# A change to a kernel

A Trainium2 kernel in raw Bass. Each change is traced through the code before it is run; then its result is given, and at the end why.

## The inputs

From the reference program:

~~~python
D_MODEL = 1024
BATCH = 1
SEQ = 256
DEPTH = 2
DEC_BATCH = 8
DEC_SEQ = 8
PAST_LEN = 2048
PAGE_SIZE = 128
N_EVEN = (DEPTH + 1) // 2
N_ODD = DEPTH // 2
N_MLA_HEADS = 8
Q_LORA = 256
KV_LORA = 256
D_NOPE = 64
D_ROPE = 32
D_V = 64
ROPE_BASE = 10000.0
MLA_SCALE = (D_NOPE + D_ROPE) ** -0.5
SWA_GROUPS = ((128, 1), (512, 4), (2048, 16))
N_SWA_GROUPS = 3
SWA_HEADS_PER_GROUP = 4
N_SWA_HEADS = N_SWA_GROUPS * SWA_HEADS_PER_GROUP
SWA_HEAD_DIM = 128
SWA_SCALE = SWA_HEAD_DIM ** -0.5
N_BUCKETS = 32
MAX_DISTANCE = 2048
IN_ATTN = Q_LORA + KV_LORA + D_ROPE + 3 * N_SWA_HEADS * SWA_HEAD_DIM
OUT_ATTN = N_MLA_HEADS * D_V + SWA_HEADS_PER_GROUP * SWA_HEAD_DIM
D_CONV = D_MODEL
CONV_WIDTH = 3
N_MEM = 256
N_MEM_HEADS = 4
MEM_HEAD_DIM = D_MODEL // N_MEM_HEADS
MEM_SCALE = MEM_HEAD_DIM ** -0.5
N_KEYS = 128
N_EXPERTS = N_KEYS * N_KEYS
N_PEER_HEADS = 8
D_KEY = 256
D_KEY_HALF = D_KEY // 2
TOPK = 16
PEER_BLOCK = 128
Q_BLOCK = 128
LN_EPS = 1e-5
~~~

The reference program's inputs, by name, type and shape:

~~~text
x_prompt: float32 [1, 256, 1024]
x_sample: float32 [8, 8, 1024]
cache_mla: float32 [1, 160, 128, 288]
page_table: int32 [8, 16]
cache_swa_w128: float32 [1, 8, 128, 2, 4, 128]
cache_swa_w512: float32 [1, 8, 512, 2, 4, 128]
cache_swa_w2048: float32 [1, 8, 2048, 2, 4, 128]
state_conv: float32 [1, 8, 2, 1024]
cache_mem_kv: float32 [2, 8, 256, 2, 4, 256]
mem_prompt: float32 [1, 256, 1024]
attn_w_in: float32 [1, 1024, 5152]
mla_q_norm: float32 [1, 256]
mla_kv_norm: float32 [1, 256]
mla_w_uq: float32 [1, 256, 768]
mla_w_uk: float32 [1, 256, 8, 64]
mla_w_uv: float32 [1, 256, 8, 64]
attn_w_out: float32 [1, 1024, 1024]
rel_bias: float32 [32, 12]
conv_w_in: float32 [1, 1024, 3072]
conv_w: float32 [1, 3, 1024]
conv_w_out: float32 [1, 1024, 1024]
mem_wq: float32 [2, 1024, 1024]
mem_wk: float32 [2, 1024, 1024]
mem_wv: float32 [2, 1024, 1024]
mem_wo: float32 [2, 1024, 1024]
ln_mix_g: float32 [2, 1024]
ln_mix_b: float32 [2, 1024]
ln_mem_g: float32 [2, 1024]
ln_mem_b: float32 [2, 1024]
ln_ffn_g: float32 [2, 1024]
ln_ffn_b: float32 [2, 1024]
peer_wq: float32 [2, 1024, 2048]
peer_subkeys: float32 [2, 8, 2, 128, 128]
peer_u: float32 [2, 16384, 1024]
peer_v: float32 [2, 16384, 1024]
~~~

## The kernel

This version passes the check below. Parts that the changes do not touch are left out, as marked.

~~~python
import math
import numpy as np
import concourse.bass as bass
from concourse import mybir
from contextlib import ExitStack, contextmanager
F32 = mybir.dt.float32
I32 = mybir.dt.int32
U32 = mybir.dt.uint32
ALU = mybir.AluOpType
ACT = mybir.ActivationFunctionType
AX = mybir.AxisListType.X
ds = bass.ds
STAGES = []
P = 128
D = 1024
KC = D // P
SEQ = 256
DEC_B, DEC_S = 8, 8
T = SEQ + DEC_B * DEC_S
TILES = [(0, 128), (128, 128), (256, 64)]
PROMPT_TILES = TILES[:2]
DEPTH = 2
# ... lines 23 to 25 left out
Q_LORA = KV_LORA = 256
NOPE, ROPE, D_V = 64, 32, 64
MLA_H = 8
MLA_SCALE = (NOPE + ROPE) ** -0.5
MLA_ROW = KV_LORA + ROPE
PAGE_ROW = KV_LORA + MLA_ROW
PAGE_PARTS = 12
# ... lines 33 to 35 left out
SWA_GROUPS = ((128, 1), (512, 4), (2048, 16))
# ... lines 37 to 40 left out
N_MEM, MEM_H, MEM_D = 256, 4, 256
# ... lines 42 to 60 left out
def wait(eng, sem, n):
    if not isinstance(n, int) or n > 0:
        eng.wait_ge(sem, n)
class Chain:
    def __init__(self, eng, sem, start=0):
        self.eng, self.sem, self.n, self.start = eng, sem, 0, start
# ... lines 67 to 70 left out
class Kernel:
    def __init__(self, nc, ctx, io):
        self.nc, self.ctx, self.io = nc, ctx, io
        self.copied = ctx.enter_context(nc.semaphore("swa_copied"))
        self.by_dist_stored = ctx.enter_context(nc.semaphore("by_dist_stored"))
        self.bias_spread = ctx.enter_context(nc.semaphore("bias_spread"))
        self.bias_tabled = ctx.enter_context(nc.semaphore("bias_tabled"))
        self.window_stored = ctx.enter_context(nc.semaphore("window_stored"))
        self.mem_keys_landed = [ctx.enter_context(nc.semaphore(f"mem_keys_landed{n}")) for n in range(4)]
        self.mem_values_landed = [ctx.enter_context(nc.semaphore(f"mem_values_landed{n}")) for n in range(4)]
        self.first_landed = ctx.enter_context(nc.semaphore("first_landed"))
        self.query_landed = ctx.enter_context(nc.semaphore("query_landed"))
        self.table_landed = ctx.enter_context(nc.semaphore("table_landed"))
        self.queries_zeroed, self.n_zeroed = ctx.enter_context(nc.semaphore("queries_zeroed")), 0
        self.final_landed, self.final_var, self.final_root, self.final_normed, self.final_stored = [
            ctx.enter_context(nc.semaphore(f"final_{n}")) for n in ("landed", "var", "root", "normed", "stored")]
        self.wq_landed = [ctx.enter_context(nc.semaphore(f"wq_landed{n}")) for n in range(4)]
        self.pages_early = ctx.enter_context(nc.semaphore("pages_early"))
        self.pages_later = ctx.enter_context(nc.semaphore("pages_later"))
        self.bias_landed = ctx.enter_context(nc.semaphore("bias_landed"))
# ... lines 91 to 96 stand in the diff
        self.held, self.bank, self.blocks, self.bank_size = [], 0, 0, 36
        names = [f"rows_landed{g}" for g in range(GATHERING)]
        self.gathered = {n: ctx.enter_context(nc.semaphore(n)) for n in names}
        self.first_sem = max(s.num for s in self.gathered.values()) + 1
        self.ps = ctx.enter_context(nc.psum_tensor("ps", [P, 8, 512], F32))
# ... lines 102 to 104 left out
        self.xT = self.sb(ctx, "xT", [P, KC, T])
        self.first_weights = self.h[:, :, :].rearrange("p i d -> p (i d)")[:, 0:KC * 272].rearrange("p (c n) -> p c n", c=KC)
    def sb(self, ctx, name, shape, dt=F32, side="left"):
        return ctx.enter_context(self.nc.sbuf_tensor(name, shape, dt, side=side))
    def plan_copies(self):
        io, pieces, zero_rows = self.io, [], []
# ... lines 111 to 123 left out
    def copy_some(self, eng, n):
        for _ in range(min(n, len(self.copies) - self.n_copied)):
            dst, src = self.copies[self.n_copied]
            eng.dma_start(dst, src).then_inc(self.copied, 16)
            self.n_copied += 1
    def store_zero_rows(self, eng):
        for dst, src in self.zero_rows:
            eng.dma_start(dst, src).then_inc(self.copied, 16)
    def sem(self, name):
        num = self.first_sem + self.bank * self.bank_size + len(self.held)
        assert len(self.held) < self.bank_size
        self.held.append(self.nc.alloc_semaphore(name=name, num=num))
        return self.held[-1]
    @contextmanager
    def block(self):
        STAGES.append(self.held[0].name if self.held else "-")
        if self.blocks >= 2:
            first = self.first_sem + (self.bank + 1) % 3 * self.bank_size
            self.nc.sync.sem_clear(range(first, first + self.bank_size))
# ... lines 143 to 146 left out
        self.held, self.bank, self.blocks = [], (self.bank + 1) % 3, self.blocks + 1
def start_stage(k):
    nc, io = k.nc, k.io
    with ExitStack() as ctx:
# ... lines 151 to 154 left out
        jobs = []
# ... lines 156 to 180 left out
        def _(act):
            for n, (_, rows, dst, t0, half) in enumerate(jobs):
                act.wait_ge(turned, n + 1)
                bank = k.ps[:, n % 2, :].rearrange("p (j t) -> p j t", j=4)
                act.activation(dst[:, half * 4:half * 4 + 4, t0:t0 + rows], bank[:, :, 0:rows],
                               ACT.Copy).then_inc(bank_free, 1)
def gemm_stage(k, name, jobs, beside=None, copies=(), slots=2, ahead=None, room=None, first_slot=0, behind=None):
    nc = k.nc
    with ExitStack() as ctx:
        ring = k.sb(ctx, name + "_w", [P, slots, KC * 512]) if room is None else room
        landed = [k.sem(f"{name}_w_landed{s}") for s in range(slots)]
# ... lines 192 to 229 left out
        def _(pe):
            for kind, aT, w, chunk, out, pairs, base in plan():
                kc = aT.shape[1]
                def product(i):
# ... lines 234 to 306 left out
    def __init__(self, k, ctx, name, slots, tile=None, first_slot=0):
        self.k, self.slots, self.ahead, self.first_slot = k, slots, 0, first_slot
        self.tile = k.sb(ctx, name + "_w", [P, slots, KC * 512]) if tile is None else tile
# ... lines 310 to 313 left out
        src = w[:, (2 * i + n % 2) * chunk:(2 * i + n % 2 + 1) * chunk].rearrange("(c p) n -> p c n", p=P)
# ... lines 315 to 317 left out
    def load_ahead(self, sp, job, free=None):
        self.k.n_ahead += 16
        self.next_ahead = self.k.n_ahead
        kept, self.first_slot = self.first_slot, self.first_slot if free is None else self.next_slot
# ... lines 322 to 330 left out
def joined_stage(k, name, ring, out_job, norm, mid=(), last=(), turn_at=0, memT=None, copies=(), zeros_behind=None, head=None, beside=None, next_job=None, rest=None, beside_loads=None):
    nc = k.nc
    gain_src, shift_src = norm
    units = [(job, i) for job in ([out_job] if out_job else []) + list(mid) + list(last)
             for i in range(job[2].shape[1] // job[3] // 2)]
# ... lines 336 to 338 left out
    with ExitStack() as ctx:
# ... lines 340 to 343 left out
        NR = ring.slots
        w_landed = [k.sem(f"{name}_w_landed{s}") for s in range(NR)]
        chunk_done, bank_free = k.sem(name + "_chunk_done"), k.sem(name + "_bank_free")
        landed, mem_landed = k.sem(name + "_landed"), k.sem(name + "_mem_landed")
# ... lines 348 to 360 left out
        first = 1 if head is not None else 2 if ring.ahead else 0
# ... lines 362 to 562 left out
    def __init__(self, k, job, banks, landed, due, regions):
        self.k, self.regions, self.banks, self.landed, self.due = k, regions, banks, landed, due
        _, self.aT, self.w, self.chunk, _ = job
        self.pieces = {}
        for s, region, c0, n in regions:
            for i in range(n):
                self.pieces[s, c0 + i] = region[:, i * self.chunk:(i + 1) * self.chunk]
# ... lines 570 to 574 left out
    def place(self, name):
        if self.landed[1] is None:
            self.landed[1] = self.k.sem(name + "_second_landed")
        self.tile_done, self.tile_taken = self.k.sem(name + "_tile_done"), self.k.sem(name + "_tile_taken")
# ... lines 579 to 593 left out
    def take(self, dve, s, i):
        dve.wait_ge(self.tile_done, 2 * s + i + 1)
        x = self.k.x[:, i, s * self.chunk:(s + 1) * self.chunk]
        dve.scalar_tensor_tensor(out=x, in0=x, scalar=ALPHA, in1=self.k.ps[:, self.banks[i], :],
                                 op0=ALU.mult, op1=ALU.add).then_inc(self.tile_taken, 1)
# ... lines 599 to 601 left out
        t0, rows = TILES[2]
# ... lines 603 to 608 left out
        rows = TILES[2][1]
# ... lines 610 to 615 left out
    def __init__(self, k, layer, front, ring, out_job, norm):
        self.k, self.ring, self.norm, self.done = k, ring, norm, len(TILES) * layer
        _, self.aT, _, self.chunk, _ = out_job
        rows = front[:, 4 * D:6 * D]
        self.gain, self.shift = rows[:, 0:D], rows[:, D:2 * D]
    def place(self, ctx, name):
        k = self.k
        self.stats = k.sb(ctx, name + "_norm_stats", [P, 3, 2, 6])
        self.mv = k.sb(ctx, name + "_norm_mean_var", [P, 3, 2])
        self.rstd = k.sb(ctx, name + "_norm_rstd", [P, 3])
        self.tile_done = k.sem(name + "_tile_done")
        self.turned, self.taken = k.sem(name + "_norm_turned"), k.sem(name + "_taken")
    def load(self, sp):
        for dst, src in zip((self.gain, self.shift), self.norm):
            sp.dma_start(dst, bass.AP(src.tensor, src.offset, [[0, P], [1, D]])).then_inc(self.k.final_landed, 16)
    def product(self, pe, i):
        k, (t0, rows) = self.k, TILES[i]
        for s in range(2):
            if i == 0:
                pe.wait_ge(k.w_ahead[s], self.ring.ahead)
            for c in range(KC):
                mm = pe.matmul(k.ps[:, 4 * s + i, :], self.aT[:, c, t0:t0 + rows], self.ring.view(s, KC, self.chunk)[:, c, :],
                               start=c == 0, stop=c == KC - 1)
        mm.then_inc(self.tile_done, 1)
    def product_of_halves(self, pe, i):
        k, (t0, rows) = self.k, TILES[i]
# ... lines 642 to 647 left out
        k, rows = self.k, TILES[i][1]
        pe.wait_ge(k.final_normed, self.done + i + 1)
        for half in range(2):
# ... lines 651 to 658 left out
        k, rows = self.k, TILES[i][1]
# ... lines 660 to 662 left out
        k, (t0, rows) = self.k, TILES[i]
        for half in range(2):
# ... lines 665 to 669 left out
        k, rows = self.k, TILES[2][1]
# ... lines 671 to 675 left out
        k, rows = self.k, TILES[i][1]
# ... lines 677 to 687 left out
        for half in range(2):
# ... lines 689 to 701 left out
    def __init__(self, k, front, g, b, y):
        self.k, self.y, self.sources, self.done = k, y, (g, b), len(TILES) * DEPTH
        rows = front[:, 4 * D:]
        self.gain, self.shift = rows[:, 0:D], rows[:, D:2 * D]
        self.stats = rows[:, 2 * D:2 * D + 36].rearrange("p (i h n) -> p i h n", i=3, h=2)
        self.mv = rows[:, 2 * D + 36:2 * D + 42].rearrange("p (i n) -> p i n", i=3)
        self.rstd = rows[:, 2 * D + 42:2 * D + 45]
    def load(self, sp):
        for n, src in enumerate(self.sources):
            sp.dma_start((self.gain, self.shift)[n], bass.AP(src.tensor, src.offset, [[0, P], [1, D]])).then_inc(self.k.final_landed, 16)
    def vector(self, dve, link, i):
        k, rows = self.k, TILES[i][1]
        x, stats, mv, rstd = k.x[0:rows, i, :], self.stats[0:rows, i], self.mv[0:rows, i], self.rstd[0:rows, i:i + 1]
        link(dve.scalar_tensor_tensor(out=x, in0=x, scalar=ALPHA, in1=k.h[0:rows, i, :], op0=ALU.mult, op1=ALU.add))
        for half in range(2):
# ... lines 717 to 727 left out
        k, rows = self.k, TILES[i][1]
        act.wait_ge(k.final_var, self.done + i + 1)
        act.activation(self.rstd[0:rows, i:i + 1], self.rstd[0:rows, i:i + 1], ACT.Sqrt).then_inc(k.final_root, 1)
    def store(self, sp, i):
        k, rows = self.k, TILES[i][1]
        sp.wait_ge(k.final_normed, self.done + i + 1)
        sp.dma_start(self.y[i], k.x[0:rows, i, :]).then_inc(k.final_stored, 16)
# ... lines 735 to 753 left out
def attend_prompt(k, name, units, cols, scale, mask_scales, beside=None, room=None):
# ... lines 755 to 767 left out
        o_ready, o_taken = k.sem(name + "_o_ready"), k.sem(name + "_o_taken")
        block = ctx.enter_context(k.block())
        U = len(units)
# ... lines 771 to 825 left out
                dve.scalar_tensor_tensor(out=dst, in0=src, scalar=mask_scales, in1=units[u]["bias"],
                                         op0=ALU.mult, op1=ALU.add).then_inc(s_read, 1) \
# ... lines 828 to 839 left out
            def take(u):
                dve.wait_ge(o_ready, u + 1)
                for b, dst in enumerate(units[u]["outs"]):
                    last = dve.tensor_copy(dst, k.ps[:, 6 + u % 2, b * P:(b + 1) * P])
                last.then_inc(o_taken, 1)
# ... lines 845 to 872 left out
    def __init__(self, k, qT):
        self.k, self.qT, self.heads = k, qT, qT.shape[1]
        flat = k.h[:, :, :].rearrange("p i d -> p (i d)")[:, 0:DEC_B * self.heads * PAD]
        self.tile = flat.rearrange("p (u a q) -> p u a q", u=DEC_B, a=self.heads)
# ... lines 877 to 889 left out
        GROUPS = DEC_B // GB
# ... lines 891 to 900 left out
        o_taken, o_turned, out_done = k.sem(name + "_o_taken"), k.sem(name + "_o_turned"), k.sem(name + "_out_done")
        early = a.get("early")
# ... lines 903 to 912 left out
            def load_keys(u):
                for j in range(NPART):
                    m = u * NPART + j
                    if m < a["keys_ahead"]:
                        continue
                    wait(sp, k_used, m - KS + 1)
                    a["load_keys"](sp, u, j, m % KS).then_inc(k_landed[m % KS], 16)
# ... lines 920 to 1074 left out
    def __init__(self, k, ctx, e):
        self.k, self.e = k, e
        self.wq = k.sb(ctx, "qs_wq", [P, 2, MLA_H * (NOPE + 2 * ROPE)])
        self.wuk = k.sb(ctx, "qs_wuk", [P, 2, MLA_H * NOPE])
        self.csT = k.sb(ctx, "qs_csT", [P, 2, T])
        self.gq, self.gkv = k.sb(ctx, "lt_gq", [P, Q_LORA]), k.sb(ctx, "lt_gkv", [P, KV_LORA])
        self.cs = k.sb(ctx, "lt_cs", [P, 3, 2, 16])
    def load(self, sp):
        k, io = self.k, self.k.io
        for dst, src in ((self.gq, io["mla_q_norm"]), (self.gkv, io["mla_kv_norm"])):
# ... lines 1085 to 1094 left out
    nc, io = k.nc, k.io
# ... lines 1096 to 1107 left out
        rows = e["rows"]
# ... lines 1109 to 1174 left out
    io = k.io
# ... lines 1176 to 1192 left out
def query_stage(k, e, weights, pages, bias):
    nc, io = k.nc, k.io
    with ExitStack() as ctx:
# ... lines 1196 to 1272 left out
        def _(dve):
            dve.wait_ge(k.query_landed, weights.due)
            for g in range(2):
                dve.wait_ge(rope_made, g + 1)
                wait(dve, rope_taken, g)
                for v in range(2):
                    last = dve.tensor_tensor(out=rot[:, v, :], in0=k.ps[:, 4 + 2 * g + v, 0:T], in1=csT[:, v, :], op=ALU.mult)
# ... lines 1280 to 1294 left out
def mla_values_stage(k, e):
    nc, io = k.nc, k.io
    with ExitStack() as ctx:
        wuv = e["wuv"]
        made = k.sem("mv_made")
# ... lines 1300 to 1315 left out
class BiasByDistance:
    def __init__(self, k, ctx):
        self.k = k
        self.rows = 3 * (N_BUCKETS + 1)
        self.hot = k.sb(ctx, "bs_hot", [self.rows, N_DIST])
        self.byd = k.sb(ctx, "bs_by_dist", [3 * SWA_H, N_DIST])
        self.rel = k.sb(ctx, "bs_rel", [self.rows, 3 * SWA_H])
        self.chunks = [(c, min(512, N_DIST - c)) for c in range(0, N_DIST, 512)]
    def place(self):
        self.made = self.k.sem("bs_made")
    def load(self, sp):
        k, io = self.k, self.k.io
# ... lines 1328 to 1334 left out
    def vector(self, dve):
        for n, (c0, w) in enumerate(self.chunks):
            dve.wait_ge(self.made, n + 1)
            dve.tensor_copy(self.byd[:, c0:c0 + w], self.k.ps[0:3 * SWA_H, 2 + n, 0:w])
    def store(self, pool):
        k = self.k
        pool.dma_start(k.io["bias_by_dist"].rearrange("g h n -> (g h) n"), self.byd[:, :]).then_inc(k.by_dist_stored, 16)
    def spread(self, pool):
        k, io = self.k, self.k.io
# ... lines 1344 to 1347 left out
class BiasTables:
    first = 16 * (4 * DEC_S + 24)
    count = first + 16 * SWA_H * (PACK - 1)
    def __init__(self, k, Bp, Bs):
        self.k, self.Bp, self.Bs = k, Bp, Bs
        self.zeroed = k.sem("bs_zeroed")
    def gpsimd(self, pool):
# ... lines 1355 to 1377 left out
        pool.wait_ge(k.bias_tabled, BiasTables.first)
# ... lines 1379 to 1382 left out
class Stores:
    def __init__(self, begin, sem, due, ahead=None, queries=None):
        self.begin, self.sem, self.due, self.ahead, self.queries = begin, sem, due, ahead, queries
# ... lines 1386 to 1391 left out
    def gpsimd(self, pool):
        if self.queries:
            self.queries(pool)
    def tensor(self, pe, u):
# ... lines 1396 to 1402 stand in the diff
        block = ctx.enter_context(k.block())
        if stores:
            @block.sync
            def _(sp):
# ... lines 1407 to 1412 stand in the diff
                    mm = pe.transpose(k.ps[0:src.shape[1], n % 4, j * P:j * P + rows], src, k.ident[0:rows, 0:rows])
                mm.then_inc(turned, 1)
        @block.scalar
        def _(act):
            for n, (srcs, rows, dst) in enumerate(jobs):
                act.wait_ge(turned, n + 1)
                src = k.ps[0:srcs[0].shape[1], n % 4, :].rearrange("p (j t) -> p j t", j=4)[:, 0:len(srcs), 0:rows]
                act.activation(dst, src, ACT.Copy).then_inc(taken, 1)
def even_mixer(k, oT, out_job, next_job, rooms):
    nc, io = k.nc, k.io
    w_in = io["attn_w_in"][0]
    first = Q_LORA + KV_LORA + ROPE
    with ExitStack() as ctx:
        e = {"oT": oT}
        with ExitStack() as c1:
            rows = e["rows"] = k.sb(c1, "e_rows", [P, 3, MLA_ROW])
# ... lines 1429 to 1438 left out
            pages = LatentPages(k, c1, e)
            with ExitStack() as cb:
                bias = BiasByDistance(k, cb)
                with ExitStack() as c2:
# ... lines 1443 to 1445 left out
                    def behind(sp):
                        bias.load(sp)
                        weights.load(sp)
                        pages.load_table(sp)
                        k.copy_some(sp, DEC_B)
                    gemm_stage(k, "lat", [("tok", k.xT, w_in[:, 0:first], 272, e["latent"])], behind=behind,
                               room=e["ring"][:, 0:2 * KC * 512].rearrange("p (a n) -> p a n", a=2),
# ... lines 1453 to 1460 stand in the diff
            kT = k.sb(c1, "e_kT", [P, 12, T])
            e["bias_s"] = k.sb(c1, "e_bias_s", [P, SWA_KEYS])
            arena = k.sb(c1, "e_arena", [P, 15360])
            room = swa_room(arena, e["ring"])
            with ExitStack() as c2:
                kv = arena[:, 0:9216].rearrange("p (i n) -> p i n", i=3)
# ... lines 1467 to 1475 left out
                early = EarlyProjection(k, out_job, (4, 6), [k.first_landed, None], (64, 32), [
# ... lines 1477 to 1486 left out
                queries = PackedQueries(k, swa_qT)
                units = []
                for qb in range(2):
                    n = (qb + 1) * P
                    for h in range(SWA_H):
                        scores, keys = [], []
                        for g in range(3):
                            q = swa_qT[:, 4 * g + h, qb * P:(qb + 1) * P]
                            for kb in range(qb + 1):
# ... lines 1496 to 1498 left out
                                keys.append((c0, [kv[:, kb, v0:v0 + P]]))
                        units.append({"scores": scores, "keys": keys, "bias": Bp[:, h, qb, :, 0:n],
                                      "outs": [e["oT"][:, 4 + h, qb * P:(qb + 1) * P]]})
                attend_prompt(k, "swp", units, 3 * SEQ, 1.0, SWA_SCALE, Stores(
                    lambda sp: store_windows(k, kv, sp), k.window_stored, 0,
                    None, queries.gpsimd), e["ring"][:, 0:4608])
# ... lines 1505 to 1511 stand in the diff
        s, p = (hf[:, 1024 * i:1024 * (i + 1)].rearrange("p (a e n) -> p a e n", a=2, e=2) for i in range(2))
        pT = hf[:, 2048:3072].rearrange("p (a j n) -> p a j n", a=2, j=4)
        stat = k.sb(ctx, "mlp_stat", [P, 2, 4, 2])
        scored, s_read, max_ready = k.sem("mlp_scored"), k.sem("mlp_s_read"), k.sem("mlp_max")
# ... lines 1516 to 1521 stand in the diff
        def keys(u):
            return (units[u][0] + 1) * P
        def queries(u):
            return slice(units[u][0] * P, (units[u][0] + 1) * P)
        def score_banks(u):
# ... lines 1527 to 1533 stand in the diff
        @block.tensor
        def _(pe):
            def scores(u):
                pair, n, qs = units[u][1], keys(u), queries(u)
# ... lines 1538 to 1554 left out
                        j = half * nk + kb
                        mm = pe.transpose(k.ps[:, 4 + u % 2, j * P:(j + 1) * P], p[:, u % 2, half, kb * P:(kb + 1) * P], k.ident[:, :])
                mm.then_inc(turned, 1)
# ... lines 1558 to 1568 stand in the diff
            scores(0)
# ... lines 1570 to 1579 stand in the diff
            link = Chain(dve, chain)
            def maxima(u):
                n = keys(u)
# ... lines 1583 to 1605 left out
        def _(act):
            def exps(u):
# ... lines 1608 to 1610 left out
                for half in range(2):
                    last = act.activation(p[:, u % 2, half, 0:n], s[:, u % 2, half, 0:n], ACT.Exp,
                                          bias=stat[:, u % 2, 1, half:half + 1], scale=MLA_SCALE,
                                          accum_out=stat[:, u % 2, 2, half:half + 1])
# ... lines 1615 to 1631 stand in the diff
        self.k, self.e = k, e
        ring, part = e["ring"], 4 * PAGE_ROW
        starts = [0, part, 4 * KC * 512 - 2 * part, 4 * KC * 512 - part, 2 * part, 3 * part, 4 * part]
        self.parts = [ring[:, c:c + part].rearrange("p (j n) -> p j n", j=4) for c in starts]
        self.q = ring[:, 5 * part:5 * part + 2 * DEC_B * MLA_H * DEC_S].rearrange("p (c u h s) -> p c u h s", c=2, u=DEC_B, h=MLA_H)
        self.mask = k.sb(ctx, "ms_mask", [P, DEC_S])
        self.table = ring[:, 11904:11904 + DEC_B * N_PAGES].bitcast(I32)
    def load_table(self, sp):
        io, landed = self.k.io, self.k.table_landed
        sp.dma_start(self.table[:, :], bass.AP(io["page_table"].tensor, 0, [[0, P], [1, DEC_B * N_PAGES]])).then_inc(landed, 16)
        sp.dma_start(self.mask[0:64, :], io["causal_new"]).then_inc(landed, 16)
    def load_early(self, sp):
        sp.wait_ge(self.k.table_landed, 32)
        for n in PARTS_EARLY:
            self.load_part(sp, self.parts[n], self.k.pages_early, self.numbers(sp, n))
# ... lines 1647 to 1652 stand in the diff
        sp.dma_start(self.e["ring"][:, 3 * KC * 512:].rearrange("p (c n) -> p c n", c=KC),
                     self.k.io["attn_w_in"][0][:, first + 3 * GW:first + 3 * GW + 512].rearrange("(c p) n -> p c n", p=P)
                     ).then_inc(self.k.first_landed, 16)
# ... lines 1656 to 1659 left out
    def load_part(self, sp, pages, landed, page_numbers):
        for j, page in enumerate(page_numbers):
            sp.dma_start(pages[:, j, :],
                         self.k.io["mla_pages"][ds(page, 1)].rearrange("a p c -> (a p) c")).then_inc(landed, 16)
def mla_sample(k, e, latent):
    nc, io = k.nc, k.io
    with ExitStack() as ctx:
# ... lines 1667 to 1672 left out
        half = PAST // 2
# ... lines 1674 to 1677 left out
        landed = [k.sem(f"mls_landed{i}") for i in range(PAGE_PARTS)]
# ... lines 1679 to 1682 left out
        o_taken, o_turned, out_done = k.sem("mls_o_taken"), k.sem("mls_o_turned"), k.sem("mls_out_done")
        block = ctx.enter_context(k.block())
        C, PG = 3, 3
# ... lines 1686 to 1691 left out
        def _(sp):
# ... lines 1693 to 1696 left out
            for n in range(FIRST_PART, 4 * DEC_B):
                wait(sp, v_used, n - PAGE_PARTS + 1)
                latent.load_part(sp, slot(n), landed[n % PAGE_PARTS], latent.numbered.pop(n))
                if n + len(PARTS_NUMBERED_AHEAD) < 4 * DEC_B:
                    latent.numbered[n + len(PARTS_NUMBERED_AHEAD)] = latent.numbers(sp, n + len(PARTS_NUMBERED_AHEAD))
                if n % 4 == 3:
# ... lines 1703 to 1708 stand in the diff
        @block.tensor
        def _(pe):
            def wait_part(n):
# ... lines 1712 to 1715 left out
                else:
                    pe.wait_ge(landed[n % PAGE_PARTS], 64 * ((n - FIRST_PART) // PAGE_PARTS + 1))
            def q(u, t):
                return latent.q[:, t, u].rearrange("p h s -> p (h s)")
            def score(u):
                for c in range(2):
                    idx = C * u + c
                    pages = [slot(4 * u + 2 * r + c) for r in range(2)]
# ... lines 1724 to 1730 left out
                    for part in range(4):
                        for r in range(2):
                            bank = k.ps[64 * r:64 * r + 64, idx % 4, :].rearrange("p (a b) -> p a b", a=4)
# ... lines 1734 to 1755 left out
            def values(u):
                pe.wait_ge(pT_ready, PG * u + 2)
                wait(pe, o_taken, u)
# ... lines 1759 to 1786 left out
        def _(act):
# ... lines 1788 to 1792 left out
            for u in range(DEC_B):
                wait(act, v_used, 4 * u)
                for g in range(PG):
                    act.wait_ge(p_turned, PG * u + g + 1)
                    bank = k.ps[:, 4 + (PG * u + g) % 2, :]
# ... lines 1798 to 1867 left out
def swa_sample(k, e, queries, kT, room, ahead, early):
    io = k.io
# ... lines 1870 to 1890 left out
    def values(slot, kk, h):
# ... lines 1892 to 1913 left out
class Memory:
    def __init__(self, k, layer, front):
        io = k.io
        self.layer = layer
        sizes = [4 * D, KC * N_MEM, 8 * T, 8 * T]
        kv, mem, oT, qT = [front[:, sum(sizes[:i]):sum(sizes[:i + 1])] for i in range(4)]
        self.weights = kv.rearrange("p (c n) -> p c n", c=KC)
        self.kv = kv.rearrange("p (i n) -> p i n", i=2)
        self.T = mem.rearrange("p (c n) -> p c n", c=KC)
        self.oT, self.qT = [x.rearrange("p (a t) -> p a t", a=8) for x in (oT, qT)]
        self.queries = ("feat", k.xT, io["mem_wq"][layer], 512, self.qT[:, :, :].rearrange("p a t -> p (a t)"))
# ... lines 1925 to 1930 stand in the diff
        self.k, self.layer = k, layer
        self.S = ctx.enter_context(k.nc.sbuf_tensor(f"p{layer}e_S", [P, N_KEYS, T - P], F32, side="right"))
        self.flat = self.S[:, :, :].rearrange("p a t -> p (a t)")
        n = KC * 512
        self.wq = [self.flat[:, i * n:(i + 1) * n].rearrange("p (c n) -> p c n", c=KC) for i in range(4)]
        self.memory_keys = self.flat[:, 0:2 * n].rearrange("p (u a m) -> p u a m", u=4, a=2 * MEM_H)
        self.memory_values = self.flat[:, 2 * n:4 * n].rearrange("p (u i d) -> p u i d", u=4, i=2)
        self.ring = self.flat[:, 4 * n:6 * n].rearrange("p (a n) -> p a n", a=2)
    def load(self, sp, n):
        src = self.k.io["peer_wq"][self.layer][:, n * 512:(n + 1) * 512].rearrange("(c p) n -> p c n", p=P)
        sp.dma_start(self.wq[n], src).then_inc(self.k.wq_landed[n], 16)
class MemoryCaches:
    def __init__(self, k, layer, room, keys_early=0, values_early=0):
        self.k, self.layer, self.keys, self.values = k, layer, room.memory_keys, room.memory_values
        self.keys_early, self.values_early = keys_early, values_early
    def load_keys(self, sp, u, slot):
        return sp.dma_start(self.keys[:, slot, :, :], self.k.io["mem_kT"][self.layer, u])
    def load_values(self, sp, u, slot):
        src = self.k.io["cache_mem_kv"][self.layer, u, :, 1].rearrange("(i p) h d -> p i (h d)", p=P)
        return sp.dma_start(self.values[:, slot, :, :], src)
    def load_early(self, sp):
        for u in range(self.keys_early):
            self.load_keys(sp, u, u).then_inc(self.k.mem_keys_landed[u], 16)
        for u in range(self.values_early):
            self.load_values(sp, u, u).then_inc(self.k.mem_values_landed[u], 16)
    def load_ahead(self, sp):
        for u in range(self.keys_early, 4):
            self.load_keys(sp, u, u).then_inc(self.k.mem_keys_landed[u], 16)
        for u in range(self.values_early, 4):
            self.load_values(sp, u, u).then_inc(self.k.mem_values_landed[u], 16)
def memory_attention(k, memory, ring, caches):
    nc, io, layer = k.nc, k.io, memory.layer
    n_ = f"m{layer}"
    qT, oT, mkv = memory.qT, memory.oT, memory.kv
    with ExitStack() as ctx:
        keys, cache = caches.keys, caches.values
        queries = PackedQueries(k, qT)
        with ExitStack() as c1:
# ... lines 1969 to 1975 stand in the diff
                for h in range(MEM_H):
                    units.append({
                        "scores": [(0, N_MEM, [(qT[:, 2 * h + c, qs], kT[:, 2 * h + c, :]) for c in range(2)])],
                        "bias": None,
# ... lines 1980 to 1988 stand in the diff
            o_tok = k.sb(c1, n_ + "_so", [P, PACK * MEM_D])
            qst = queries.tile
            def scores(u, part, slot):
                yield 0, 0, N_MEM, True, [[(qst[:, u, 2 * h + c, :], keys[:, slot, 2 * h + c, :]) for c in range(2)]
# ... lines 1993 to 2010 left out
class Convolution:
    def __init__(self, k, ctx, prod, cT):
        self.k, self.prod, self.cT = k, prod, cT
        self.up = k.sb(ctx, "c_up", [P, 8, SEQ + 2])
        self.us = k.sb(ctx, "c_us", [P, 8, DEC_B, DEC_S + 2])
        self.state = k.sb(ctx, "c_state", [2 * DEC_B, D])
        self.taps = k.sb(ctx, "c_taps", [3, D])
        self.tapT = k.sb(ctx, "c_tapT", [P, 8, 3])
        self.tail = k.sb(ctx, "c_tail", [P, 8, 32])
        self.tail_tok = k.sb(ctx, "c_tail_tok", [18, D])
        self.landed, self.turned, self.taken = k.sem("c_landed"), k.sem("c_turned"), k.sem("c_taken")
        self.zeroed, self.u_ready, self.chain = k.sem("c_zeroed"), k.sem("c_u_ready"), k.sem("c_chain")
        self.tail_ready, self.tail_turned, self.tail_taken = k.sem("c_tail_ready"), k.sem("c_tail_turned"), k.sem("c_tail_taken")
        self.stored = k.sem("c_stored")
    def sync(self, sp):
        io = self.k.io
        sp.dma_start(self.state[:, :], io["state_conv"][0].rearrange("b s d -> (b s) d")).then_inc(self.landed, 16)
        sp.dma_start(self.taps[:, :], io["conv_w"][0]).then_inc(self.landed, 16)
    def sync_last(self, sp):
        io = self.k.io
# ... lines 2031 to 2036 left out
    def tensor(self, pe):
        k = self.k
        pe.wait_ge(self.landed, 32)
# ... lines 2040 to 2044 left out
        pe.wait_ge(self.taken, 2)
# ... lines 2046 to 2061 left out
        for half in range(2):
            act.activation(self.tail_tok[:, half * 512:(half + 1) * 512], self.k.ps[0:18, half, :],
                           ACT.Copy).then_inc(self.tail_taken, 1)
    def vector(self, dve, chunk_taken, before):
# ... lines 2066 to 2069 left out
        for half in range(2):
            c0, kept = 4 * half, 8 * half
# ... lines 2072 to 2074 left out
            for c in range(4):
                last = dve.tensor_tensor(out=us[:, c0 + c, :, 2:],
# ... lines 2077 to 2079 left out
            for step in range(3):
                for c in range(c0, c0 + 4):
# ... lines 2082 to 2084 left out
                    for o, i_ in zip(outs, ins):
                        if step == 0:
                            last = dve.tensor_scalar(out=o, in0=i_, scalar1=w, scalar2=None, op0=ALU.mult)
                        else:
                            last = dve.scalar_tensor_tensor(out=o, in0=i_, scalar=w, in1=o, op0=ALU.mult, op1=ALU.add)
# ... lines 2090 to 2093 left out
        for half in range(2):
# ... lines 2095 to 2097 left out
def peer(k, layer, room, front, before, next_keys=None, final=None):
    nc, io, name = k.nc, k.io, f"p{layer}e"
    H2 = 2 * PEER_H
    CHUNKS, BLOCKS, QB = 4, 4, 5
    STEPS = N_KEYS
    TD, D0 = T - P, P
    TG = 4
    GROUPS = TD // TG
# ... lines 2106 to 2115 left out
    with ExitStack() as ctx:
        pqT = k.sb(ctx, f"p{layer}_qT", [P, H2, T])
        S = room.S
# ... lines 2119 to 2144 left out
        half = cut_off(2 * HK).bitcast(U32).rearrange("p (a n) -> p a n", a=2)
# ... lines 2146 to 2159 left out
        landed = k.sem(name + "_landed")
# ... lines 2161 to 2192 left out
        def _(sp):
            def load_u(i):
                if i < STEPS:
                    if i >= NU:
                        sp.wait_ge(dotted, i - NU + 1)
                    sp.dma_start(ur[:, i % NU, :, :], io["peer_uT"][layer, i]).then_inc(u_landed[i % NU], 16)
            def load_v(i):
                if i < STEPS:
                    if i >= NV:
                        sp.wait_ge(v_used, i - NV + 1)
                    sp.dma_start(vr[:, i % NV, :], io["peer_v"][layer, i * P:(i + 1) * P]).then_inc(v_landed[i % NV], 16)
# ... lines 2204 to 2206 left out
            sp.dma_start(subT, io["peer_subT"][layer]).then_inc(landed, 16)
            sp.dma_start(iota[:, :], bass.AP(io["iota"].tensor, 0, [[0, P], [1, N_KEYS]])).then_inc(landed, 16)
# ... lines 2209 to 2215 stand in the diff
                    load_v((i - VALUES_FROM) // 2)
            for i in range(STEPS - LAST_SPREAD):
                load_u(LAST_SPREAD + i)
# ... lines 2219 to 2226 left out
            if next_keys is not None:
# ... lines 2228 to 2231 left out
                sp.dma_start(gf[:, 0:KC * N_MEM].rearrange("p (c n) -> p c n", c=KC), io["mem_T"]).then_inc(k.w_ahead[1], 16)
# ... lines 2233 to 2247 left out
        def _(dve):
# ... lines 2249 to 2277 left out
            def choose(i, n):
# ... lines 2279 to 2301 left out
                for a in range(2):
                    last = dve.tensor_tensor(out=hots[a], in0=iota[0:n, 0:TOPK].unsqueeze(1).to_broadcast([n, HK, TOPK]),
# ... lines 2304 to 2307 left out
                for a in range(2):
                    hot4 = (cand, cand2)[a][0:n]
                    last = dve.tensor_tensor(out=hot4, in0=hot4,
# ... lines 2311 to 2420 left out
        def _(act):
            def take_q(b, t0, n):
                act.wait_ge(q_done, (b if t0 == 0 else CHUNKS * BLOCKS + b) + 1)
                bank = q_bank(b if t0 == 0 else CHUNKS * BLOCKS + b)
# ... lines 2425 to 2519 left out
        def _(pe):
# ... lines 2521 to 2593 left out
            pe.wait_ge(before.taken, 2)
            for b in range(CHUNKS * BLOCKS):
# ... lines 2596 to 2598 left out
                if b == BLOCKS:
                    pe.wait_ge(before.taken, 8)
# ... lines 2601 to 2620 left out
            pe.wait_ge(weight_ready, GROUPS)
# ... lines 2622 to 2628 left out
def decode_step(nc, io):
    with ExitStack() as ctx:
        k = Kernel(nc, ctx, io)
        start_stage(k)
        rooms = ctx.enter_context(ExitStack())
        y = [io["y_prompt"][0, 0:P], io["y_prompt"][0, P:SEQ], io["y_sample"].rearrange("b s d -> (b s) d")]
        norm_of = {kind: [(io[f"ln_{kind}_g"][layer], io[f"ln_{kind}_b"][layer]) for layer in range(DEPTH)]
                   for kind in ("mix", "mem", "ffn")}
# ... lines 2637 to 2649 stand in the diff
            memory_attention(k, memory, ring, MemoryCaches(k, 0, room))
        peer(k, 0, room, front, NormBeforeExperts(k, 0, front, ring, memory.out, norm_of["mem"][0]), io["mem_wk"][1])
        rooms.close()
        with ExitStack() as c1:
            memory = Memory(k, 1, front)
            with ExitStack() as c2:
# ... lines 2656 to 2658 left out
                with ExitStack() as c3:
                    prod = k.sb(c3, "c_prod", [P, 24, T])
                    convolution = Convolution(k, c3, prod, cT)
                    joined_stage(k, "nf0", ring, None, norm_of["ffn"][0], mid=[memory.keys],
                                 last=[("feat", k.xT, io["conv_w_in"][0], 512,
                                        prod[:, :, :].rearrange("p a t -> p (a t)"))],
                                 turn_at=1, memT=memory.T, copies=(0, 0, 2, 2, 2, 2, 2, 1),
# ... lines 2666 to 2670 left out
                joined_stage(k, "nx1", ring, conv_out, norm_of["mix"][1],
                             mid=[memory.values], last=[memory.queries], turn_at=1,
                             copies=(0, 0, 2, 2, 2, 2), beside_loads=(2, caches.load_early))
# ... lines 2674 to 2679 left out
        with ExitStack() as c1:
            block = c1.enter_context(k.block())
            @block.scalar
            def _(act):
                k.copy_some(act, len(k.copies))
                act.wait_ge(k.copied, 16 * (len(k.copies) + len(k.zero_rows)))
def constants():
    pos = np.concatenate([np.arange(SEQ), np.tile(PAST + np.arange(DEC_S), DEC_B)]).astype(np.float32)
    half = ROPE // 2
# ... lines 2689 to 2708 left out
def layouts(inputs):
# ... lines 2710 to 2723 left out
    near, mid, far = (inputs[f"cache_swa_w{w}"][0] for w, _ in SWA_GROUPS)
    far = far.reshape(DEC_B, 8, 16, 16, 2, SWA_H, SWA_D)[:, :, :, 0:DEC_S].reshape(DEC_B, 8 * P, 2, SWA_H, SWA_D)
    rows = np.concatenate([near, mid, far], axis=1)
# ... lines 2727 to 2730 left out
    keys = inputs["cache_mem_kv"][:, :, :, 0].reshape(DEPTH, DEC_B, N_MEM, MEM_H, 2, P)
# ... lines 2732 to 2752 left out
    arrays, io = {}, {}
# ... lines 2754 to 2767 left out
        io[n] = nc.dram_tensor("in_" + n, a.shape, _mybir.dt.from_np(a.dtype), kind="ExternalInput").ap()
    for n, shape in OUTPUTS:
        io[n] = nc.dram_tensor("out_" + n, shape, _mybir.dt.float32, kind="ExternalOutput").ap()
    for n, shape in SCRATCH:
        io[n] = nc.dram_tensor("scratch_" + n, shape, _mybir.dt.float32, kind="Internal").ap()
# ... lines 2773 to 2775 left out
~~~

## The check

Each version is built for the chip and then run in the instruction-level simulator with its race detector on. The run must end, and the outputs must be finite and agree with the reference within bounds. A version can fail by a data race, a semaphore race, a deadlock, NaN or inf, wrong values, a read of memory that it has not written, or a refusal by the build. The simulator fills memory that was never written with NaN and refuses most reads of bytes that still belong to an earlier tile.

## Change 1, to the kernel above

~~~diff
--- before.py
+++ after.py
@@ -91,6 +91,8 @@
         self.w_ahead = [ctx.enter_context(nc.semaphore(f"w_ahead{n}")) for n in range(2)]
         self.n_ahead = 0
         self.keys_landed = [ctx.enter_context(nc.semaphore(f"keys_landed{n}")) for n in range(SWA_KEY_SLOTS)]
+        self.mem_keys_stored = ctx.enter_context(nc.semaphore("mem_keys_stored"))
+        self.mem_keys_back = ctx.enter_context(nc.semaphore("mem_keys_back"))
         self.mem_kv_stored = ctx.enter_context(nc.semaphore("mem_kv_stored"))
         self.zeros = self.sb(ctx, "zeros", [P, 512])
         (self.copies, self.zero_rows), self.n_copied = self.plan_copies(), 0
@@ -1396,7 +1398,7 @@
         pass
     def scalar(self, act, u):
         pass
-def turn_stage(k, name, jobs, stores=None):
+def turn_stage(k, name, jobs, stores=None, landed=None):
     nc = k.nc
     with ExitStack() as ctx:
         turned, taken = k.sem(name + "_turned"), k.sem(name + "_taken")
@@ -1407,6 +1409,8 @@
                 stores(sp)
         @block.tensor
         def _(pe):
+            if landed:
+                pe.wait_ge(*landed)
             for n, (srcs, rows, dst) in enumerate(jobs):
                 wait(pe, taken, n - 3)
                 for j, src in enumerate(srcs):
@@ -1453,8 +1457,11 @@
                                ahead=(k.first_weights, k.first_landed, 16))
                     latent_stage(k, e, weights, bias)
                     query_stage(k, e, weights, pages, bias)
-                mla_prompt(k, e, pages, bias)
+                kept = c1.enter_context(ExitStack())
+                memory_keys = MemoryKeysBeside(k, kept)
+                mla_prompt(k, e, pages, bias, memory_keys)
             mla_sample(k, e, pages)
+            kept.close()
             mla_values_stage(k, e)
         with ExitStack() as c1:
             swa_qT = k.sb(c1, "e_swa_qT", [P, 12, T])
@@ -1505,7 +1512,48 @@
             begun = Ring(k, c1, "nx0", 4, e["ring"][:, :].rearrange("p (a n) -> p a n", a=4), first_slot=1)
             swa_sample(k, e, queries, kT, room, lambda sp: begun.load_ahead(sp, next_job), early)
     return begun, early
-def mla_prompt(k, e, pages, bias):
+class MemoryKeysBeside:
+    COLS = 256
+    CHUNKS = D // COLS
+    GROUPS = 2 * CHUNKS
+    def __init__(self, k, kept):
+        self.k = k
+        self.rows = k.sb(kept, "mk_rows", [P, 2, D], side="right")
+    def place(self, ctx):
+        k = self.k
+        self.T = k.sb(ctx, "mk_T", [P, KC, N_MEM], side="right")
+        self.w = k.sb(ctx, "mk_w", [P, 2, KC, self.COLS], side="right")
+        self.mem_landed = k.sem("mk_mem_landed")
+        self.w_landed = [k.sem(f"mk_w_landed{s}") for s in range(2)]
+        self.made, self.taken = k.sem("mk_made"), k.sem("mk_taken")
+    def load_mem(self, sp):
+        sp.dma_start(self.T[:, :, :], self.k.io["mem_T"]).then_inc(self.mem_landed, 16)
+    def load_weights(self, sp, q):
+        if q >= 2:
+            sp.wait_ge(self.made, 2 * (q - 1))
+        src = self.k.io["mem_wk"][0][:, q * self.COLS:(q + 1) * self.COLS].rearrange("(c p) n -> p c n", p=P)
+        sp.dma_start(self.w[:, q % 2, :, :], src).then_inc(self.w_landed[q % 2], 16)
+    def store(self, sp):
+        sp.dma_start(self.k.io["mem_kv_prompt"][0, 0, :, 0].rearrange("(i p) h d -> p i (h d)", p=P),
+                     self.rows[:, :, :]).then_inc(self.k.mem_keys_stored, 16)
+    def bank(self, g):
+        return self.k.ps[:, 7, 0:self.COLS]
+    def product(self, pe, g):
+        q, i = divmod(g, 2)
+        if g == 0:
+            pe.wait_ge(self.mem_landed, 16)
+        if i == 0:
+            pe.wait_ge(self.w_landed[q % 2], 16 * (q // 2 + 1))
+        wait(pe, self.taken, g)
+        for c in range(KC):
+            mm = pe.matmul(self.bank(g), self.T[:, c, i * P:(i + 1) * P], self.w[:, q % 2, c, :],
+                           start=c == 0, stop=c == KC - 1)
+        mm.then_inc(self.made, 1)
+    def take(self, act, g):
+        q, i = divmod(g, 2)
+        act.wait_ge(self.made, g + 1)
+        act.activation(self.rows[:, i, q * self.COLS:(q + 1) * self.COLS], self.bank(g), ACT.Copy).then_inc(self.taken, 1)
+def mla_prompt(k, e, pages, bias, memory_keys):
     nc = k.nc
     hf = k.h[:, :, :].rearrange("p i d -> p (i d)")
     with ExitStack() as ctx:
@@ -1516,6 +1564,7 @@
         exp_done, p_ready, chain = k.sem("mlp_exp"), k.sem("mlp_p_ready"), k.sem("mlp_chain")
         turned, pT_ready = k.sem("mlp_turned"), k.sem("mlp_pT_ready")
         o_ready, o_taken = k.sem("mlp_o_ready"), k.sem("mlp_o_taken")
+        memory_keys.place(ctx)
         block = ctx.enter_context(k.block())
         units = [(qb, pair) for qb in range(2) for pair in range(MLA_H // 2)]
         U = len(units)
@@ -1527,7 +1576,15 @@
             return k.ps[:, 2 * (u % 2):2 * (u % 2) + 2, 0:keys(u)]
         @block.sync
         def _(sp):
+            memory_keys.load_mem(sp)
+            memory_keys.load_weights(sp, 0)
             pages.load_later(sp)
+            memory_keys.load_weights(sp, 1)
+            for q in range(2, memory_keys.CHUNKS):
+                memory_keys.load_weights(sp, q)
+            pages.number_ahead(sp)
+            sp.wait_ge(memory_keys.taken, memory_keys.GROUPS)
+            memory_keys.store(sp)
         @block.gpsimd
         def _(pool):
             bias.spread(pool)
@@ -1558,11 +1615,11 @@
             def values(u):
                 pair, nk = units[u][1], keys(u) // P
                 pe.wait_ge(pT_ready, u + 1)
-                wait(pe, o_taken, u - 1)
+                wait(pe, o_taken, u)
                 for kb in range(nk):
                     for half in range(2):
                         h = 2 * pair + half
-                        mm = pe.matmul(k.ps[64 * half:64 * half + 64, 6 + u % 2, 0:P],
+                        mm = pe.matmul(k.ps[64 * half:64 * half + 64, 6, 0:P],
                                        e["vp"][:, kb, D_V * h:D_V * (h + 1)], pT[:, u % 2, half * nk + kb, :],
                                        start=kb == 0, stop=kb == nk - 1)
                 mm.then_inc(o_ready, 1)
@@ -1570,10 +1627,12 @@
             scores(1)
             for u in range(U):
                 if u > 0:
+                    memory_keys.product(pe, u - 1)
                     values(u - 1)
                 turn(u)
                 if u + 2 < U:
                     scores(u + 2)
+            memory_keys.product(pe, U - 1)
             values(U - 1)
         @block.vector
         def _(dve):
@@ -1615,17 +1674,19 @@
                 last.then_inc(exp_done, 1)
             def take(u):
                 act.wait_ge(o_ready, u + 1)
-                act.activation(e["oT"][:, units[u][1], queries(u)], k.ps[:, 6 + u % 2, 0:P], ACT.Copy).then_inc(o_taken, 1)
+                act.activation(e["oT"][:, units[u][1], queries(u)], k.ps[:, 6, 0:P], ACT.Copy).then_inc(o_taken, 1)
             exps(0)
             for u in range(U):
                 n = 2 * keys(u)
                 act.wait_ge(turned, u + 1)
                 wait(act, o_ready, u - 1)
                 act.activation(pT[:, u % 2].rearrange("p j n -> p (j n)")[:, 0:n], k.ps[:, 4 + u % 2, 0:n], ACT.Copy).then_inc(pT_ready, 1)
+                if u > 0:
+                    take(u - 1)
+                    memory_keys.take(act, u - 1)
                 if u + 1 < U:
                     exps(u + 1)
-                if u > 0:
-                    take(u - 1)
+            memory_keys.take(act, U - 1)
             take(U - 1)
 class LatentPages:
     def __init__(self, k, ctx, e):
@@ -1647,6 +1708,7 @@
     def load_later(self, sp):
         for n in PARTS_LATER:
             self.load_part(sp, self.parts[n], self.k.pages_later, self.numbers(sp, n))
+    def number_ahead(self, sp):
         self.numbered = {n: self.numbers(sp, n) for n in PARTS_NUMBERED_AHEAD}
     def load_projection(self, sp):
         first = Q_LORA + KV_LORA + ROPE
@@ -1703,6 +1765,7 @@
                     load_new(n // 4)
             sp.wait_ge(v_used, 4 * (DEC_B - 1))
             latent.load_projection(sp)
+            sp.wait_ge(k.mem_keys_stored, 16)
         @block.gpsimd
         def _(pool):
             pool.memset(mask[64:128, :], DISALLOWED).then_inc(masked, 1)
@@ -1925,6 +1988,10 @@
         self.keys = ("tok", self.T, io["mem_wk"][layer], 512, self.kv[:, :, 0:D])
         self.values = ("tok", self.T, io["mem_wv"][layer], 512, self.kv[:, :, D:2 * D])
         self.out = ("tok", self.oT, io["mem_wo"][layer], 512, k.h)
+        self.io, self.keys_back = io, k.mem_keys_back
+    def load_keys(self, sp):
+        src = self.io["mem_kv_prompt"][0, 0, :, 0].rearrange("(i p) h d -> p i (h d)", p=P)
+        sp.dma_start(self.kv[:, :, 0:D], src).then_inc(self.keys_back, 16)
 class ExpertRoom:
     chunks = 4
     def __init__(self, k, ctx, layer):
@@ -1969,7 +2036,8 @@
             kT = k.sb(c1, n_ + "_kT", [P, 8, N_MEM])
             turn_stage(k, n_ + "kturn", [
                 ([mkv[:, i, (4 * half + j) * P:(4 * half + j + 1) * P] for j in range(4)], P,
-                 kT[:, 4 * half:4 * half + 4, i * P:(i + 1) * P]) for i in range(2) for half in range(2)])
+                 kT[:, 4 * half:4 * half + 4, i * P:(i + 1) * P]) for i in range(2) for half in range(2)],
+                landed=(k.mem_keys_back, 16) if layer == 0 else None)
             units = []
             for qb in range(2):
                 qs = slice(qb * P, (qb + 1) * P)
@@ -1980,9 +2048,10 @@
                         "keys": [(kb * P, [mkv[:, kb, D + (2 * h + c) * P:D + (2 * h + c + 1) * P] for c in range(2)])
                                  for kb in range(2)],
                         "outs": [oT[:, 2 * h + c, qs] for c in range(2)]})
+            first = 1 if layer == 0 else 0
             attend_prompt(k, n_ + "p", units, N_MEM, MEM_SCALE, 1.0, Stores(
-                lambda sp: sp.dma_start(io["mem_kv_prompt"][layer, 0].rearrange("(i p) c h d -> p i (c h d)", p=P),
-                                        mkv[:, :, :]).then_inc(k.mem_kv_stored, 16),
+                lambda sp: sp.dma_start(io["mem_kv_prompt"][layer, 0, :, first:].rearrange("(i p) c h d -> p i (c h d)", p=P),
+                                        mkv[:, :, first * D:]).then_inc(k.mem_kv_stored, 16),
                 k.mem_kv_stored, 16 * (layer + 1), caches.load_ahead, queries.gpsimd))
         with ExitStack() as c1:
             s, pT = k.sb(c1, n_ + "_ss", [P, N_MEM]), k.sb(c1, n_ + "_spT", [P, 2, P])
@@ -2209,7 +2278,7 @@
             for i in range(LAST_SPREAD):
                 load_u(i)
                 if i == NU - 1 and layer == 0:
-                    k.copy_some(sp, 3)
+                    k.copy_some(sp, 6)
                 if i == VALUES_FROM:
                     sp.wait_ge(chosen, 3)
                 if 0 <= i - VALUES_FROM < 2 * NV and (i - VALUES_FROM) % 2 == 0:
@@ -2637,13 +2706,13 @@
         with ExitStack() as c1:
             oT = k.sb(rooms, "e_oT", [P, 8, T], side="right")
             attention_out = ("tok", oT, io["attn_w_out"][0], 512, k.h)
-            begun, early = even_mixer(k, oT, attention_out, ("tok", k.xT, io["mem_wk"][0], 512, k.h), rooms)
+            begun, early = even_mixer(k, oT, attention_out, ("tok", k.xT, io["mem_wv"][0], 512, k.h), rooms)
             front = k.sb(ctx, "front", [P, 11 * D])
             memory = Memory(k, 0, front)
             with ExitStack() as c2:
                 joined_stage(k, "nx0", begun, None, norm_of["mix"][0],
-                             mid=[memory.keys, memory.values], last=[memory.queries], turn_at=2, memT=memory.T,
-                             copies=(0, 0, 0, 2, 0, 3), zeros_behind=5, rest=early)
+                             mid=[memory.values], last=[memory.queries], turn_at=1, memT=memory.T,
+                             copies=(0, 0, 0, 2), zeros_behind=3, rest=early, beside_loads=(2, memory.load_keys))
             rooms.close()
             room = ExpertRoom(k, rooms, 0)
             ring = Ring(k, c1, "nm0", 2, room.ring)
~~~

### Trace

1. The hunks in order.
- `Kernel`: semaphores `mem_keys_stored`, `mem_keys_back`.
- `turn_stage`: optional `landed` wait on TensorE.
- `even_mixer`: stack `kept` on `c1`, tile `mk_rows` [128, 2, 1024] on the right side, closed after `mla_sample`.
- `MemoryKeysBeside`: `mk_T` [128, 8, 256], `mk_w` [128, 2, 8, 256], five stage semaphores, bank 7 columns 0:256, store into `mem_kv_prompt[0, 0, :, 0]`.
- `mla_prompt`: `place`; a longer sync stream; `values` and `take` on bank 6 only, `o_taken` wait raised to `u`; `product` on TensorE; ScalarE loop reordered.
- `LatentPages`: `number_ahead` split from `load_later`.
- `mla_sample`: final wait on `mem_keys_stored`.
- `Memory.load_keys`: DRAM to `kv[:, :, 0:D]`, raising `keys_back`.
- `memory_attention`: `kturn` waits for layer 0; layer 0 stores only values.
- `peer`: `copy_some` 3 to 6.
- `decode_step`: ahead job `mem_wv`, `nx0` without `memory.keys`, `turn_at=1`, new `copies`, `zeros_behind=3`, `beside_loads=(2, memory.load_keys)`.

2. Counts. U = 2 × 4 = 8. `CHUNKS` = 1024 // 256 = 4, `GROUPS` = 8. TensorE issues `product(0..6)` in the loop and `product(7)` after it; ScalarE issues eight `memory_keys.take`. `taken` reaches 8, the value `sp.wait_ge(memory_keys.taken, memory_keys.GROUPS)` needs. Stage semaphores: ten printed before, at most one more on the line that holds `max_ready`, plus five: 16, under `bank_size` 36.

3. Operands. `product`: stationary `T[:, c, i*128:(i+1)*128]` is 128×128, moving `w[:, q % 2, c, :]` is 128×256, output 256 fp32 columns, within one bank. With `start=c == 0` each group clears its own bits, and no other group uses bank 7 now. ScalarE copies PSUM to SBUF in fp32. `rows[:, i, q*256:...]` over q 0..3 and i 0..1 covers all of `mk_rows`. `mem_T` is loaded into a [P, KC, N_MEM] view in `peer` as well, so the shape agrees. Token i×128+p lands in `rows[p, i]`, matching `"(i p) h d -> p i (h d)"`.

4. Can a weight slot be overwritten while read? Slot 0 gets q=2 after `made >= 2`, so products 0 and 1 are complete. Slot 1 gets q=3 after `made >= 4`, products 2 and 3. TensorE waits `w_landed[0] >= 16` at g=0, `w_landed[1] >= 16` at g=2, `w_landed[0] >= 32` at g=4, `w_landed[1] >= 32` at g=6. Could a second DMA fill an earlier count? The q=2 DMA is issued only after product 1, which follows the 16-wait at g=0; q=3 likewise follows g=2. One DMA is in flight per semaphore, as the Trainium skill, "DMA: Bandwidth & Descriptors", demands.

5. Bank 7. `product(g)` waits `taken >= g`, so copy g-1 has finished; `take(g)` waits `made >= g+1`. Within this stage the only printed earlier users of bank 7 were `values` and `take`, both moved. `score_banks` uses 0..3 and `turn` 4..5.

6. Bank 6. `values(u)` waits `o_taken >= u`, the end of `take(u-1)`; `take(u)` waits `o_ready >= u+1`. The two halves write partitions 0:64 and 64:128, different quadrants, so each `start` clears only its own, per the Trainium skill, "PSUM — Partial Sum Buffer". ScalarE may read bank 6 while TensorE writes bank 7: separate banks.

7. Is there a cycle? TensorE: scores(0), scores(1), turn(0), scores(2), product(0), values(0), turn(1), scores(3), product(1), values(1), turn(2). ScalarE: exps(0), pT(0), exps(1), pT(1), take(0), mk(0), exps(2), pT(2), take(1), mk(1), exps(3).
- product(0) needs only DMAs issued first on the sync queue; values(0) needs pT(0).
- turn(1) needs exps(1), issued right after pT(0).
- product(1) needs mk(0), which follows pT(1) (turn(1), done) and take(0) (values(0), done).
- values(1) needs take(0). turn(2) needs exps(2), behind mk(0), which needs product(0).
- Middle, u=5: product(4) needs mk(3) from ScalarE trip 4, resting on turn(4), values(3), product(3), all earlier on TensorE, and weights q=2, resting on product(1).
- End: turn(7), product(7), values(7). product(7) needs mk(6) of trip 7, after pT(7), take(6): turn(7), values(6) done. ScalarE ends mk(7), take(7), matching TensorE's order.
The waits of `scores`, `turn`, `exps` and the vector stream are left out. scores(u+2) is issued before values(u); if it needs exps(u) or exps(u+1): exps(u+1) stands behind take(u-1) and mk(u-1), which need values(u-1) and product(u-1), both issued before scores(u+2). The reorder therefore adds only backward dependencies.

8. Did the ScalarE reorder remove an ordering? `take` now precedes `exps(u+1)`. `take` touches `oT` and bank 6, mk touches `mk_rows` and bank 7, `exps` touches `s`, `p`, `stat`: disjoint. `wait(act, o_ready, u - 1)` still guards `pT[:, u % 2]` against values(u-2).

9. Sync stream. The waits on `made` 2 and 4 and on `taken` 8 need nothing issued later on that queue. `number_ahead` runs in the same stage on the same engine, so `numbered` exists before `mla_sample`; the body of `numbers` is left out.

10. The store outlives its stage. It reads `mk_rows` after `taken >= 8`. `mk_rows` belongs to `kept`, and `sp.wait_ge(k.mem_keys_stored, 16)` ends `mla_sample` before `kept.close()`. `mem_keys_stored` is a kernel-long semaphore, outside the cleared banks. Allocation order: `mk_rows` goes on the right above `e_oT`; `mk_T` and `mk_w` above it are freed first; `cb` frees left tiles. Each side unwinds in order among printed tiles. Growth is 8 + 8 + 16 = 32 KiB a partition at `mla_prompt`, 8 KiB during `mla_sample`; the sizes of the other tiles are left out, so no total can be formed. All loads into `mk_T` and `mk_w` are awaited by TensorE inside the stage.

11. The read back. `load_keys` reads the DRAM bytes of step 10 from the sync queue, several stages after the same engine passed `mem_keys_stored >= 16`: ordered. Its destination is `front[:, 0:1024]` and `front[:, 2048:3072]`. `self.weights` aliases these bytes, and `front` may overlay tiles freed by `even_mixer`; whether `nx0` or `rest=early` still reads them at unit 2 lies in omitted lines. `memory.values` writes the disjoint columns D:2D. `kturn` reads after `pe.wait_ge(k.mem_keys_back, 16)`, one DMA on that semaphore. Layer 1 passes `None`.

12. Output store. Layer 0 writes `[:, 1:]` from `mkv[:, :, 1024:]`, 1024 columns each side; keys came from step 10, so no byte is written twice or missed. Layer 1 has `first = 0`, the whole row. `mem_kv_stored` still gains 16 per layer.

13. `nx0` units: formerly keys, values, queries (1024 // 512 // 2 = 1 each); now values, queries. The ahead load follows the first job, now `mem_wv`. Indices moved by two (`zeros_behind` 5 to 3, `copies` six to four entries) or one (`turn_at`); their use is omitted. Copies fall from 5 to 2 and `peer` gains 3; the last stage issues any remainder and waits for the full count.

14. Weighing. No printed line yields a race, a cycle or a wrong index. Open points lie in omitted code: SBUF room for 32 KiB more, the placing of `load_keys` within `nx0`, and the shifted indices. The riskiest new access is the store from `mk_rows` crossing a stage boundary and its reload; `sp.wait_ge(k.mem_keys_stored, 16)` closes it. The version is expected to pass.

Verdict before the run: it passes the check (chance of passing: 72 in 100).

### Result

The version passed the check. It also gave the right result on a Trainium2 chip.

## Why change 1 passed

A near version failed with a data race:

~~~text
PsumBankConflict: PSUM bank conflict (core 0): Activation READ(ps) and the earlier PE WRITE(ps) both use PSUM bank 6, partitions 0-31, and nothing orders them: the earlier instruction is PE instruction #182 and engine Activation is only synchronized with PE instructions through #170.
Prior Instruction I-1319 :  PE Matmult out=[dt.float32@ps_set+3328:[[4096, 128], [1, 256]]] in=[dt.float32@mk_w_set+1792:[[4096, 128], [1, 256]], dt.float32@mk_T_set+1920:[[2048, 128], [1, 128]]] start_tensor_calc=False stop_tensor_calc=True tile_size=(128, 128) tile_position=(0, 0)  update:S[mk_made]++1
[cut]
~~~

From that version to this one:

~~~diff
--- before.py
+++ after.py
@@ -1538,5 +1538,5 @@
                      self.rows[:, :, :]).then_inc(self.k.mem_keys_stored, 16)
     def bank(self, g):
-        return self.k.ps[:, 6 + (g + 1) % 2, 256:256 + self.COLS]
+        return self.k.ps[:, 7, 0:self.COLS]
     def product(self, pe, g):
         q, i = divmod(g, 2)
@@ -1545,5 +1545,5 @@
         if i == 0:
             pe.wait_ge(self.w_landed[q % 2], 16 * (q // 2 + 1))
-        wait(pe, self.taken, g - 1)
+        wait(pe, self.taken, g)
         for c in range(KC):
             mm = pe.matmul(self.bank(g), self.T[:, c, i * P:(i + 1) * P], self.w[:, q % 2, c, :],
@@ -1616,9 +1616,9 @@
                 pair, nk = units[u][1], keys(u) // P
                 pe.wait_ge(pT_ready, u + 1)
-                wait(pe, o_taken, u - 1)
+                wait(pe, o_taken, u)
                 for kb in range(nk):
                     for half in range(2):
                         h = 2 * pair + half
-                        mm = pe.matmul(k.ps[64 * half:64 * half + 64, 6 + u % 2, 0:P],
+                        mm = pe.matmul(k.ps[64 * half:64 * half + 64, 6, 0:P],
                                        e["vp"][:, kb, D_V * h:D_V * (h + 1)], pT[:, u % 2, half * nk + kb, :],
                                        start=kb == 0, stop=kb == nk - 1)
@@ -1675,5 +1675,5 @@
             def take(u):
                 act.wait_ge(o_ready, u + 1)
-                act.activation(e["oT"][:, units[u][1], queries(u)], k.ps[:, 6 + u % 2, 0:P], ACT.Copy).then_inc(o_taken, 1)
+                act.activation(e["oT"][:, units[u][1], queries(u)], k.ps[:, 6, 0:P], ACT.Copy).then_inc(o_taken, 1)
             exps(0)
             for u in range(U):
@@ -1682,9 +1682,9 @@
                 wait(act, o_ready, u - 1)
                 act.activation(pT[:, u % 2].rearrange("p j n -> p (j n)")[:, 0:n], k.ps[:, 4 + u % 2, 0:n], ACT.Copy).then_inc(pT_ready, 1)
-                if u + 1 < U:
-                    exps(u + 1)
                 if u > 0:
                     take(u - 1)
                     memory_keys.take(act, u - 1)
+                if u + 1 < U:
+                    exps(u + 1)
             memory_keys.take(act, U - 1)
             take(U - 1)
~~~

The risk lay in fitting the key product into banks 6 and 7, which `values` alternated over. The deciding rule comes from the Trainium skill, "PSUM — Partial Sum Buffer": two engines on one bank × quadrant collide even at disjoint columns. The message agrees, naming bank and partitions, not bytes.

The near version kept `6 + u % 2, 0:P` for `values` and `take` and put the product in `6 + (g + 1) % 2, 256:256 + self.COLS`. The named matmul reads `mk_w` and `mk_T` and writes 256 columns at offset 3328 = 6 × 512 + 256. The ScalarE reader is not printed; it is likely `take(0)`, reading bank 6 columns 0:128 after `o_ready >= 1`, while `product(1)` writes bank 6 behind `taken >= 0`, which `wait` skips. Both follow values(0), and nothing orders them. In the original kernel `wait(pe, o_taken, u - 1)` sufficed, since among printed lines only `values` wrote those banks.

The passing version gives each stream its own bank: `self.k.ps[:, 7, 0:self.COLS]` behind `wait(pe, self.taken, g)`, and bank 6 behind `wait(pe, o_taken, u)`. Each write waits for the previous copy out of its bank, and each copy waits on `made` or `o_ready`. Whether the ScalarE reorder is needed for correctness: not run.

The trace in hindsight. Steps 5 and 6 decided it: one bank per stream, with `taken >= g` and `o_taken >= u`. Step 14 ranked the `mk_rows` store as riskiest, whereas the near run shows the fault lay in bank sharing. Two details are off. Step 2 allows one more semaphore on the line that holds `max_ready`, but that line is printed whole and names three, so the count is 15, not 16; it stays under 36 either way. Step 11 speaks of unit 2, but by step 13 `nx0` now has only two units, 0 and 1; what the 2 in `beside_loads=(2, memory.load_keys)` counts stands in left-out lines. Neither touches the verdict. Steps 5 and 7 rested partly on the left-out lines of `scores`, `turn`, `exps` and the vector stream; steps 9, 10, 11 and 13 on the left-out `numbers`, tile sizes and `joined_stage`. The result settles that the added 32 KiB fits, that the reorder does not deadlock, that `load_keys`, placed by the index 2 of `beside_loads`, raises no race with readers of `front`, and that the shifted `nx0` indices give right values.

To carry over. When a new matmul stream is added to a stage whose PSUM banks are all in use, list every TensorE writer and every ScalarE or VectorE reader or writer per bank × quadrant, ignoring columns, and find the semaphore or barrier that orders each pair on two engines. Where double buffering falls to one bank, check that the producer's wait rises from `u - 1` to `u`.
